# A change to a kernel

A Trainium2 kernel in Tile. Each change is traced through the code before it is run; then its result is given, and at the end why.

## The inputs

From the reference program:

~~~python
D_MODEL = 1024
BATCH = 1
SEQ = 256
DEPTH = 2
RMS_EPS = 1e-6
Q_BLOCK = 128
NEG_INF = -1e30
T5_BUCKETS = 32
T5_MAX_EXACT = T5_BUCKETS // 2
T5_MAX_DISTANCE = 1024
DIFF_HEADS = 4
DIFF_HEAD_DIM = 64
DIFF_QK_WIDTH = DIFF_HEADS * 2 * DIFF_HEAD_DIM
DIFF_V_WIDTH = DIFF_HEADS * 2 * DIFF_HEAD_DIM
MOBA_HEADS = 4
MOBA_HEAD_DIM = 128
MOBA_BLOCK = 256
MOBA_TOPK = 3
MOBA_Q_CHUNK = 32
MOBA_WIDTH = MOBA_HEADS * MOBA_HEAD_DIM
MLA_HEADS = 8
MLA_Q_RANK = 256
MLA_KV_RANK = 128
MLA_NOPE_DIM = 64
MLA_ROPE_DIM = 32
MLA_V_DIM = 64
MLA_WIDTH = MLA_HEADS * MLA_V_DIM
ROPE_THETA = 10000.0
N_BRANCH = 3
BRANCH_WIDTH = 512
N_BIAS_HEADS = DIFF_HEADS + MOBA_HEADS
D_FF = 4 * D_MODEL
IN_SPLITS = (DIFF_QK_WIDTH, DIFF_QK_WIDTH, DIFF_V_WIDTH,
             MOBA_WIDTH, MOBA_WIDTH, MOBA_WIDTH,
             MLA_Q_RANK, MLA_KV_RANK, MLA_ROPE_DIM,
             N_BRANCH * D_MODEL)
IN_OFFSETS = tuple(sum(IN_SPLITS[:i + 1]) for i in range(len(IN_SPLITS) - 1))
def setup_inputs(seed: int = 0) -> dict:
    key = jax.random.key(seed)
    ks = jax.random.split(key, 20)
    def nrm(k, shape, scale):
        return jax.random.normal(k, shape, jnp.float32) * scale
    x = nrm(ks[0], (BATCH, SEQ, D_MODEL), 1.0)
    offsets = jax.random.randint(ks[1], (BATCH, 1), 0, 4096, dtype=jnp.int32)
    positions = offsets + jnp.arange(SEQ, dtype=jnp.int32)[None, :]
    return {
        'x': x,
        'positions': positions,
        'rel_bias': nrm(ks[2], (T5_BUCKETS, N_BIAS_HEADS), 0.5),
        'norm_mix_pre': 1.0 + nrm(ks[3], (DEPTH, D_MODEL), 0.05),
        'norm_mix_post': 1.0 + nrm(ks[4], (DEPTH, D_MODEL), 0.05),
        'norm_mlp_pre': 1.0 + nrm(ks[5], (DEPTH, D_MODEL), 0.05),
        'norm_mlp_post': 1.0 + nrm(ks[6], (DEPTH, D_MODEL), 0.05),
        'w_in': nrm(ks[7], (DEPTH, D_MODEL, D_IN), D_MODEL ** -0.5),
        'diff_lambda': nrm(ks[8], (DEPTH, 4, DIFF_HEAD_DIM), 0.1),
        'diff_subln': 1.0 + nrm(ks[9], (DEPTH, 2 * DIFF_HEAD_DIM), 0.05),
        'mla_q_norm': 1.0 + nrm(ks[10], (DEPTH, MLA_Q_RANK), 0.05),
        'mla_w_uq': nrm(ks[11], (DEPTH, MLA_Q_RANK, MLA_HEADS * (MLA_NOPE_DIM + MLA_ROPE_DIM)), MLA_Q_RANK ** -0.5),
        'mla_kv_norm': 1.0 + nrm(ks[12], (DEPTH, MLA_KV_RANK), 0.05),
        'mla_w_ukv': nrm(ks[13], (DEPTH, MLA_KV_RANK, MLA_HEADS * (MLA_NOPE_DIM + MLA_V_DIM)), MLA_KV_RANK ** -0.5),
        'w_branch': nrm(ks[14], (DEPTH, N_BRANCH, BRANCH_WIDTH, D_MODEL), BRANCH_WIDTH ** -0.5),
        'w_out': nrm(ks[15], (DEPTH, D_MODEL, D_MODEL), D_MODEL ** -0.5),
        'w_up': nrm(ks[16], (DEPTH, D_MODEL, D_FF), D_MODEL ** -0.5),
        'w_down': nrm(ks[17], (DEPTH, D_FF, D_MODEL), D_FF ** -0.5),
    }
def setup_inputs(seed=0):
    import zlib
    import numpy as np
    out = dict(_drawn_inputs(seed))
    spreads = {}
    factors = {'mla_q_norm': 5.9, 'mla_kv_norm': 3.0}
    for name, (base, spread) in spreads.items():
        noise = np.random.default_rng([zlib.crc32(name.encode()), seed]).standard_normal(out[name].shape)
        drawn = base * np.exp(spread * noise) if base else spread * noise
        out[name] = __import__('jax').numpy.asarray(drawn.astype(out[name].dtype))
    for name, factor in factors.items():
        out[name] = (out[name] * factor).astype(out[name].dtype)
    return out
~~~

## The kernel

This version passes the check below.

~~~python
import math
from contextlib import ExitStack
import concourse.bass as bass
import concourse.tile as tile
from concourse import mybir
from concourse.masks import make_identity
from concourse._compat import with_exitstack
F32 = mybir.dt.float32
F32R = mybir.dt.float32r
I32 = mybir.dt.int32
AF = mybir.ActivationFunctionType
OP = mybir.AluOpType
D = 1024
S = 256
DEPTH = 2
KT = D // 128
EPS = 1e-6
NEG = -1e30
D_FF = 4096
OFF = dict(dq=0, dk=512, dv=1024, mq=1536, mk=2048, mv=2560, c=3072, g=3488)
CW = 416
MAGIC = 12582912.0
PI_PARTS = (3.140625, 0.00096893310546875, -1.2814998626708984e-06, 1.979060471057892e-09,
            5.115907697472721e-12)
SIN_COEF = (1.0, -0.1666666716337204, 0.008333330973982811, -0.00019840845197904855,
            2.7524476990947733e-06, -2.3874981991411914e-08)
BUCKET_START = tuple(range(17)) + (21, 27, 35, 46, 59, 77, 99, 128, 166, 216)
@with_exitstack
def trunk(ctx: ExitStack, tc: tile.TileContext, x, positions, rel_bias, norm_mix_pre, norm_mix_post,
          norm_mlp_pre, norm_mlp_post, w_in, diff_lambda, diff_subln, mla_q_norm, mla_w_uq,
          mla_kv_norm, mla_w_ukv, w_branch, w_out, w_up, w_down, onehot, inv_freq, out):
    nc = tc.nc
    PSUM = bass.MemoryType.PSUM
    consts = ctx.enter_context(tc.tile_pool(name="consts", bufs=1))
    raws = ctx.enter_context(tc.tile_pool(name="raws", bufs=4))
    whi = ctx.enter_context(tc.tile_pool(name="whi", bufs=7))
    wlo = ctx.enter_context(tc.tile_pool(name="wlo", bufs=7))
    slab = ctx.enter_context(tc.tile_pool(name="slab", bufs=17))
    gpool = ctx.enter_context(tc.tile_pool(name="gates", bufs=8))
    work = ctx.enter_context(tc.tile_pool(name="work", bufs=9))
    small = ctx.enter_context(tc.tile_pool(name="small", bufs=4))
    dram = ctx.enter_context(tc.tile_pool(name="dram", bufs=1, space=bass.MemoryType.DRAM))
    p_acc = ctx.enter_context(tc.tile_pool(name="pacc", bufs=4, space=PSUM))
    p_mm = ctx.enter_context(tc.tile_pool(name="pmm", bufs=2, space=PSUM))
    p_tr = ctx.enter_context(tc.tile_pool(name="ptr", bufs=2, space=PSUM))
    def slab_tile(shape, name):
        return slab.tile(shape, F32, tag="slab", name=name)
    def slab_r(name):
        return slab.tile([128, 2, 2, 256], F32R, tag="slab", name=name)
    def work_tile(name, n=512):
        return work.tile([128, n], F32, tag="work", name=name)
    def acc_tile(name):
        return p_acc.tile([128, 512], F32, tag="acc", name=name)
    def mm_tile(name):
        return p_mm.tile([128, 512], F32, tag="mm", name=name)
    def tr_tile(name):
        return p_tr.tile([128, 512], F32, tag="tr", name=name)
    def small_tile(name, n=2, bufs=4):
        return small.tile([128, n], F32, tag=name, name=name, bufs=bufs)
    xs = [consts.tile([128, D], F32, name=f"x{t}") for t in range(2)]
    for t in range(2):
        nc.sync.dma_start(xs[t], x[0, t * 128:(t + 1) * 128, :])
    n_rows = 16 + 16 + 4 + 2 + 2
    rows = consts.tile([n_rows, 128], F32, name="rows")
    nc.gpsimd.dma_start(rows[0:16], norm_mix_pre.rearrange("l (k p) -> (l k) p", p=128))
    nc.gpsimd.dma_start(rows[16:32], norm_mlp_pre.rearrange("l (k p) -> (l k) p", p=128))
    nc.gpsimd.dma_start(rows[32:36], mla_q_norm.rearrange("l (k p) -> (l k) p", p=128))
    nc.gpsimd.dma_start(rows[36:38], mla_kv_norm)
    nc.gpsimd.dma_start(rows[38:40], diff_subln)
    ident = consts.tile([128, 128], F32, name="ident")
    make_identity(nc, ident[:])
    halves = consts.tile([128, 8], F32, name="halves")
    nc.gpsimd.memset(halves, -0.5)
    cols = consts.tile([128, n_rows], F32, name="cols")
    def setup_cols():
        p = tr_tile("pcols")
        nc.tensor.transpose(p[:, :n_rows], rows[:], ident[:n_rows, :n_rows])
        nc.vector.tensor_copy(cols, p[:, :n_rows])
    def rpow(o, v, n):
        nc.gpsimd.tensor_tensor(o, v, halves[:, :n], op=OP.pow)
    def split(dst_hi, dst_lo, src):
        nc.scalar.activation(dst_hi, src, AF.Copy)
        nc.vector.tensor_tensor(dst_lo, src, dst_hi.bitcast(F32), op=OP.subtract)
    def chunk(src, nk, c, name, parts=None):
        n = nk * c
        raw = raws.tile([128, 1024], F32, tag="raw", name=f"raw_{name}")
        rv = raw[:, :n].rearrange("p (k c) -> p k c", k=nk)
        nc.sync.dma_start(rv, src)
        hi = whi.tile([128, 1024], F32R, tag="hi", name=f"hi_{name}")
        lo = wlo.tile([128, 1024], F32R, tag="lo", name=f"lo_{name}")
        if parts is None:
            split(hi[:, :n], lo[:, :n], raw[:, :n])
        else:
            at = 0
            for v in parts(raw):
                m = v.shape[1] * v.shape[2]
                o = [t[:, at:at + m].rearrange("p (a b) -> p a b", a=v.shape[1]) for t in (hi, lo)]
                split(o[0], o[1], v)
                at += m
        return [(hi[:, k * c:(k + 1) * c], lo[:, k * c:(k + 1) * c]) for k in range(nk)]
    def wslice(w2d, k0, nk, c0, c):
        return w2d[k0 * 128:(k0 + nk) * 128, c0:c0 + c].rearrange("(k p) c -> p k c", p=128)
    def load_t(w2d, c0, c, name, kts=KT):
        nk = 1024 // c
        r = []
        for k0 in range(0, kts, nk):
            r += chunk(wslice(w2d, k0, nk, c0, c), nk, c, f"{name}_{k0}")
        return r
    def load_f(w2d, c0, name, kts=KT):
        r = []
        for k0 in range(0, kts, 4):
            r += chunk(wslice(w2d, k0, 4, c0, 256), 4, 256, f"{name}_{k0}")
        return [[(h[:, b * 128:(b + 1) * 128], l[:, b * 128:(b + 1) * 128]) for h, l in r] for b in range(2)]
    def mm3(ps, stat, mov, first, last):
        (sh, sl), (mh, ml) = stat, mov
        nc.tensor.matmul(ps, sh, mh, start=first, stop=False)
        nc.tensor.matmul(ps, sh, ml, start=False, stop=False)
        nc.tensor.matmul(ps, sl, mh, start=False, stop=last)
    def mm_group(ps, stats, movs):
        n = len(stats)
        for i in range(n):
            mm3(ps, stats[i], movs[i], i == 0, i == n - 1)
    def toks(act, t):
        return [(h[:, t * 128:(t + 1) * 128], l[:, t * 128:(t + 1) * 128]) for h, l in act]
    def new_act(name):
        return [slab_r(f"{name}{p}") for p in range(4)]
    def act_views(tiles):
        return [(tiles[k // 2][:, 0, k % 2, :], tiles[k // 2][:, 1, k % 2, :]) for k in range(KT)]
    def transpose_in(tiles, t, wcol):
        for half in range(2):
            p = tr_tile("pin")
            for j in range(4):
                k = half * 4 + j
                nc.tensor.transpose(p[:, j * 128:(j + 1) * 128], xs[t][:, k * 128:(k + 1) * 128], ident[:])
            for j in range(4):
                k = half * 4 + j
                hi = tiles[k // 2][:, 0, k % 2, t * 128:(t + 1) * 128]
                lo = tiles[k // 2][:, 1, k % 2, t * 128:(t + 1) * 128]
                src = p[:, j * 128:(j + 1) * 128]
                nc.scalar.activation(hi, src, AF.Copy, scale=cols[:, wcol + k:wcol + k + 1])
                nc.vector.scalar_tensor_tensor(lo, src, cols[:, wcol + k:wcol + k + 1], hi.bitcast(F32),
                                               op0=OP.mult, op1=OP.subtract)
    def mean_square(t, ms):
        junk = work_tile("junk", 1024 // 2)
        parts = small_tile("msp", 2)
        for h in range(2):
            nc.scalar.activation(junk, xs[t][:, h * 512:(h + 1) * 512], AF.Square, scale=1.0 / 32.0,
                                 accum_out=parts[:, h:h + 1])
        nc.vector.tensor_scalar(ms, parts[:, 0:1], parts[:, 1:2], EPS, op0=OP.add, op1=OP.add)
    def load_post(w, l):
        t = consts.tile([128, D], F32, tag="wpost", name="wpost")
        row = w[l]
        nc.sync.dma_start(t, bass.AP(tensor=row.tensor, offset=row.offset, ap=[[0, 128], [1, D]]))
        return t
    def post_norm(t, ps2, wpost, eps_col):
        parts = small_tile("pnp", 2)
        yw = slab_tile([128, D], "yw")
        for h in range(2):
            junk = work_tile("junk")
            nc.scalar.activation(junk, ps2[h][:], AF.Square, scale=1.0 / 32.0, accum_out=parts[:, h:h + 1])
            nc.vector.tensor_tensor(yw[:, h * 512:(h + 1) * 512], ps2[h][:],
                                    wpost[:, h * 512:(h + 1) * 512], op=OP.mult)
        v = small_tile("pnv", 1)
        nc.vector.tensor_scalar(v, parts[:, 0:1], parts[:, 1:2], EPS if eps_col is None else eps_col,
                                op0=OP.add, op1=OP.add)
        q = small_tile("pnq", 1)
        rpow(q, v, 1)
        for h in range(2):
            s = slice(h * 512, (h + 1) * 512)
            nc.vector.scalar_tensor_tensor(xs[t][:, s], yw[:, s], q[:, 0:1], xs[t][:, s],
                                           op0=OP.mult, op1=OP.add)
    bias = consts.tile([128, 9, 256], F32, name="bias")
    rope_c = consts.tile([128, 2, 32], F32, name="rope_c")
    rope_s = consts.tile([128, 2, 32], F32, name="rope_s")
    lam = consts.tile([128, DEPTH], F32, name="lam")
    subc = consts.tile([128, DEPTH], F32, name="subc")
    def setup_bias():
        oh = work_tile("oh", 256)[:32]
        nc.gpsimd.dma_start(oh, onehot)
        tab = consts.tile([32, 8], F32, name="tab")
        nc.gpsimd.dma_start(tab, rel_bias)
        p = tr_tile("pbias")
        nc.tensor.matmul(p[:8, :256], tab[:], oh[:], start=True, stop=True)
        cb = work_tile("cb", 384)[:9]
        nc.gpsimd.memset(cb[:, 0:127], NEG)
        nc.gpsimd.memset(cb[:, 127:384], 0.0)
        nc.vector.tensor_copy(cb[:8, 127:383], p[:8, :256])
        scr = dram.tile([9, 384], F32, name="scr")
        nc.gpsimd.dma_start(scr, cb)
        a = scr[:]
        nc.gpsimd.dma_start(bias, bass.AP(tensor=a.tensor, offset=a.offset,
                                          ap=[[1, 128], [384, 9], [1, 256]]))
    def setup_rope():
        pi = consts.tile([128, 2], I32, name="posi")
        nc.gpsimd.dma_start(pi, positions.rearrange("o (t p) -> p (o t)", p=128))
        fr = consts.tile([128, 16], F32, name="freq")
        nc.gpsimd.dma_start(fr, bass.AP(tensor=inv_freq.tensor, offset=inv_freq.offset, ap=[[0, 128], [1, 16]]))
        pf = consts.tile([128, 2], F32, name="posf")
        nc.vector.tensor_copy(pf, pi)
        def rt(name):
            return consts.tile([128, 2, 2, 16], F32, name=name)
        ang, k, z, y, d = rt("ang"), rt("rk"), rt("rz"), rt("ry"), rt("rd")
        V = nc.vector
        for t in range(2):
            for j in range(2):
                V.tensor_scalar(ang[:, t, j, :], fr, pf[:, t:t + 1], None, op0=OP.mult)
        V.tensor_scalar(k[:, :, 0, :], ang[:, :, 0, :], 1.0 / math.pi, MAGIC, op0=OP.mult, op1=OP.add)
        V.tensor_scalar(k[:, :, 1, :], ang[:, :, 1, :], 1.0 / math.pi, 0.5, op0=OP.mult, op1=OP.add)
        V.tensor_scalar(k[:, :, 1, :], k[:, :, 1, :], MAGIC, None, op0=OP.add)
        V.tensor_scalar(k, k, MAGIC, None, op0=OP.subtract)
        V.tensor_scalar(d, k, 0.5, MAGIC, op0=OP.mult, op1=OP.add)
        V.tensor_scalar(d, d, MAGIC, 2.0, op0=OP.subtract, op1=OP.mult)
        V.tensor_tensor(d, k, d, op=OP.subtract)
        V.tensor_tensor(d, d, d, op=OP.mult)
        V.tensor_scalar(d, d, -2.0, 1.0, op0=OP.mult, op1=OP.add)
        V.tensor_scalar(k[:, :, 1, :], k[:, :, 1, :], 0.5, None, op0=OP.subtract)
        for c in PI_PARTS:
            V.scalar_tensor_tensor(ang, k, -c, ang, op0=OP.mult, op1=OP.add)
        V.tensor_tensor(z, ang, ang, op=OP.mult)
        V.tensor_scalar(y, z, SIN_COEF[5], SIN_COEF[4], op0=OP.mult, op1=OP.add)
        for c in SIN_COEF[3::-1]:
            V.tensor_tensor(y, y, z, op=OP.mult)
            V.tensor_scalar(y, y, c, None, op0=OP.add)
        V.tensor_tensor(y, y, ang, op=OP.mult)
        V.tensor_tensor(y, y, d, op=OP.mult)
        V.tensor_copy(rope_c[:, :, 0:16], y[:, :, 1, :])
        V.tensor_copy(rope_c[:, :, 16:32], y[:, :, 1, :])
        V.tensor_scalar(rope_s[:, :, 0:16], y[:, :, 0, :], -1.0, None, op0=OP.mult)
        V.tensor_copy(rope_s[:, :, 16:32], y[:, :, 0, :])
    def setup_lam():
        lv = work_tile("lamv")
        nc.gpsimd.dma_start(lv, bass.AP(tensor=diff_lambda.tensor, offset=diff_lambda.offset,
                                        ap=[[0, 128], [1, DEPTH * 256]]))
        v4 = lv.rearrange("p (g two d) -> p g two d", two=2, d=64)
        pr = work_tile("lamp", 256)
        pv = pr.rearrange("p (g d) -> p g d", d=64)
        nc.vector.tensor_tensor(pv, v4[:, :, 0, :], v4[:, :, 1, :], op=OP.mult)
        dots = consts.tile([128, 2 * DEPTH], F32, name="dots")
        nc.vector.tensor_reduce(dots, pv, axis=mybir.AxisListType.X, op=OP.add)
        nc.scalar.activation(dots, dots, AF.Exp)
        for l in range(DEPTH):
            li = 0.8 - 0.6 * math.exp(-0.3 * l)
            nc.vector.tensor_scalar(lam[:, l:l + 1], dots[:, 2 * l:2 * l + 1], dots[:, 2 * l + 1:2 * l + 2], li,
                                    op0=OP.subtract, op1=OP.add)
            nc.vector.tensor_scalar(subc[:, l:l + 1], cols[:, 38 + l:39 + l], -(1.0 - li), None, op0=OP.mult)
    last_exp = [None]
    def softmax(ps, brow, tag):
        e = work_tile(f"e{tag}", 384)
        nm = small_tile("nm", 2, 6)
        sm = small_tile("sm", 2, 6)
        for qt, (c0, c1) in enumerate(((0, 128), (128, 384))):
            row = bias[:, brow, 0:c1 - c0]
            back = bass.AP(tensor=row.tensor, offset=row.offset + c1 - c0 - 1, ap=[row.ap[0], [-1, c1 - c0]])
            nc.vector.tensor_tensor_reduce(out=e[:, c0:c1], in0=ps[:, c0:c1], in1=back,
                                           scale=-1.0, scalar=3e38, op0=OP.add, op1=OP.min,
                                           accum_out=nm[:, qt:qt + 1])
            last_exp[0] = nc.scalar.activation(e[:, c0:c1], e[:, c0:c1], AF.Exp, bias=nm[:, qt:qt + 1],
                                               scale=-1.0, accum_out=sm[:, qt:qt + 1])
        return e, sm
    def scores(q, k):
        ps = acc_tile("sc")
        nc.tensor.matmul(ps[:, 0:128], q[:, 0:128], k[:, 0:128], start=True, stop=True)
        nc.tensor.matmul(ps[:, 128:384], q[:, 128:256], k, start=True, stop=True)
        return ps
    def transpose_p(p):
        ps = tr_tile("ppt")
        for j in range(3):
            nc.tensor.transpose(ps[:, j * 128:(j + 1) * 128], p[:, j * 128:(j + 1) * 128], ident[:])
        pt = work_tile("pt", 384)
        nc.scalar.activation(pt, ps[:, :384], AF.Copy)
        return pt
    def normalize_p(e, sm):
        rs = small_tile("rs", 2, 6)
        nc.vector.reciprocal(rs, sm)
        nc.vector.tensor_scalar(e[:, 0:128], e[:, 0:128], rs[:, 0:1], None, op0=OP.mult)
        nc.vector.tensor_scalar(e[:, 128:384], e[:, 128:384], rs[:, 1:2], None, op0=OP.mult)
    def av_f(ps, pt, v0, v1):
        nc.tensor.matmul(ps, v0, pt[:, 0:256], start=True, stop=False)
        nc.tensor.matmul(ps[:, 128:256], v1, pt[:, 256:384], start=False, stop=True)
    tiles = new_act("h")
    w_next = None
    def mixer(l, tiles):
        act = act_views(tiles)
        win = w_in[l]
        ms = small_tile("ms", 2, 2)
        rr = small_tile("rr", 2, 2)
        epst = small_tile("epst", 2, 2)
        rb = consts.tile([128, 256], F32, tag="rb", name="rb", bufs=1)
        wc = []
        for k0 in range(0, KT, 2):
            wc += chunk(wslice(win, k0, 2, OFF['c'], CW), 2, CW, f"c{l}_{k0}")
        pcs = []
        for t in range(2):
            transpose_in(tiles, t, l * KT)
            pc = mm_tile("pc")
            mm_group(pc[:, :CW], toks(act, t), wc)
            pcs.append(pc)
            mean_square(t, ms[:, t:t + 1])
            if l == 0 and t == 0:
                pass
        rpow(rr, ms, 2)
        nc.vector.tensor_scalar(epst, ms, EPS, None, op0=OP.mult)
        cq = slab_r("cq")
        ckv = slab_r("ckv")
        rope = work.tile([128, 2, 9, 32], F32, tag="rope", name="rope", bufs=1)
        cns = []
        for t in range(2):
            pc = pcs[t]
            junk = work_tile("junkc", 384)
            cs = small_tile("cs", 2)
            nc.scalar.activation(junk[:, 0:256], pc[:, 0:256], AF.Square, scale=1.0 / 16.0, accum_out=cs[:, 0:1])
            nc.scalar.activation(junk[:, 256:384], pc[:, 256:384], AF.Square, scale=128.0 ** -0.5,
                                 accum_out=cs[:, 1:2])
            cv = small_tile("cv", 2)
            nc.vector.tensor_scalar(cv, cs, epst[:, t:t + 1], None, op0=OP.add)
            cr = small_tile("cr", 2)
            rpow(cr, cv, 2)
            cn = work_tile("cn", 384)
            nc.scalar.activation(cn[:, 0:256], pc[:, 0:256], AF.Copy, scale=cr[:, 0:1])
            nc.vector.tensor_scalar(cn[:, 256:384], pc[:, 256:384], cr[:, 1:2], None, op0=OP.mult)
            nc.vector.tensor_scalar(rope[:, t, 8, :], pc[:, 384:416], rr[:, t:t + 1], None, op0=OP.mult)
            cns.append(cn)
        prb = tr_tile("prb")
        for t in range(2):
            nc.tensor.transpose(prb[:, t * 128:(t + 1) * 128], rr[:, t:t + 1].to_broadcast([128, 128]), ident[:])
        nc.vector.tensor_copy(rb, prb[:, :256])
        rb2 = rb[:, None, :].to_broadcast([128, 2, 256])
        def v_proj(off, name):
            w = load_t(win, off, 512, f"{name}{l}")
            v = slab_tile([128, 2, 512], name)
            for t in range(2):
                ps = mm_tile(f"p{name}")
                mm_group(ps[:], toks(act, t), w)
                nc.scalar.activation(v[:, t, :], ps[:], AF.Copy, scale=rr[:, t:t + 1])
            return v
        def qk_proj(off_q, off_k, p, scale, name):
            r = slab_tile([128, 2, 2, 256], f"{name}{p}")
            for j, off in ((0, off_q), (1, off_k)):
                w = load_f(win, off + p * 256, f"{name}{l}{p}{j}")
                ps = mm_tile(f"p{name}")
                for b in range(2):
                    mm_group(ps[:, b * 256:(b + 1) * 256], w[b], act)
                nc.vector.scalar_tensor_tensor(r[:, j], ps.rearrange("p (b s) -> p b s", b=2),
                                               scale if j == 0 else 1.0, rb2, op0=OP.mult, op1=OP.mult)
            return r
        def latents():
            for t in range(2):
                cn = cns[t]
                p = tr_tile("pcn")
                for j in range(3):
                    nc.tensor.transpose(p[:, j * 128:(j + 1) * 128], cn[:, j * 128:(j + 1) * 128], ident[:])
                for j, (dst, b, col) in enumerate(((cq, 0, 32 + 2 * l), (cq, 1, 33 + 2 * l), (ckv, 0, 36 + l))):
                    hi = dst[:, 0, b, t * 128:(t + 1) * 128]
                    lo = dst[:, 1, b, t * 128:(t + 1) * 128]
                    src = p[:, j * 128:(j + 1) * 128]
                    nc.scalar.activation(hi, src, AF.Copy, scale=cols[:, col:col + 1])
                    nc.vector.scalar_tensor_tensor(lo, src, cols[:, col:col + 1], hi.bitcast(F32),
                                                   op0=OP.mult, op1=OP.subtract)
        dv = v_proj(OFF['dv'], "dv")
        dqk = [qk_proj(OFF['dq'], OFF['dk'], p, 0.125, "dqk") for p in range(2)]
        if l == 0:
            setup_bias()
            setup_lam()
            setup_rope()
        latents()
        o_a = []
        for p in range(2):
            ot = slab_r(f"oa{p}")
            o_a.append(ot)
            for hh in range(2):
                h = 2 * p + hh
                es = []
                for c in range(2):
                    ps = scores(dqk[p][c * 64:(c + 1) * 64, 0, hh, :], dqk[p][c * 64:(c + 1) * 64, 1, hh, :])
                    es.append(softmax(ps, h, c))
                (e1, s1), (e2, s2) = es
                ratio = small_tile("ratio", 2)
                nc.vector.reciprocal(ratio, s2)
                nc.vector.scalar_tensor_tensor(ratio, ratio, lam[:, l:l + 1], s1, op0=OP.mult, op1=OP.mult)
                se = small_tile("se", 2)
                nc.gpsimd.tensor_tensor(se, s1, s1, op=OP.mult)
                nc.gpsimd.tensor_scalar(se, se, EPS, None, op0=OP.mult)
                for qt, sl in ((0, slice(0, 128)), (1, slice(128, 384))):
                    nc.vector.scalar_tensor_tensor(e1[:, sl], e2[:, sl], ratio[:, qt:qt + 1], e1[:, sl],
                                                   op0=OP.mult, op1=OP.subtract)
                pt = transpose_p(e1)
                po = tr_tile("pod")
                vs = slice(h * 128, (h + 1) * 128)
                nc.tensor.matmul(po[:, 0:128], pt[:, 0:128], dv[:, 0, vs], start=True, stop=True)
                nc.tensor.matmul(po[:, 128:256], pt[:, 128:256], dv[:, 0, vs], start=True, stop=False)
                nc.tensor.matmul(po[:, 128:256], pt[:, 256:384], dv[:, 1, vs], start=False, stop=True)
                os_ = work_tile("os", 256)
                ss = small_tile("ss", 2)
                for qt in range(2):
                    nc.scalar.activation(os_[:, qt * 128:(qt + 1) * 128], po[:, qt * 128:(qt + 1) * 128], AF.Square,
                                         scale=128.0 ** -0.5, accum_out=ss[:, qt:qt + 1])
                nc.gpsimd.tensor_tensor(ss, ss, se, op=OP.add)
                sr = small_tile("sr", 2)
                rpow(sr, ss, 2)
                for qt in range(2):
                    nc.vector.tensor_scalar(os_[:, qt * 128:(qt + 1) * 128], po[:, qt * 128:(qt + 1) * 128],
                                            sr[:, qt:qt + 1], None, op0=OP.mult)
                pt2 = tr_tile("pot")
                for qt in range(2):
                    nc.tensor.transpose(pt2[:, qt * 128:(qt + 1) * 128], os_[:, qt * 128:(qt + 1) * 128], ident[:])
                hi, lo = ot[:, 0, hh, :], ot[:, 1, hh, :]
                nc.scalar.activation(hi, pt2[:, :256], AF.Copy, scale=subc[:, l:l + 1])
                nc.vector.scalar_tensor_tensor(lo, pt2[:, :256], subc[:, l:l + 1], hi.bitcast(F32),
                                               op0=OP.mult, op1=OP.subtract)
        mv = v_proj(OFF['mv'], "mv")
        mqk = [qk_proj(OFF['mq'], OFF['mk'], p, 128.0 ** -0.5, "mqk") for p in range(2)]
        o_b = []
        for p in range(2):
            ot = slab_r(f"ob{p}")
            o_b.append(ot)
            po = acc_tile("pob")
            for hh in range(2):
                h = 2 * p + hh
                e, sm = softmax(scores(mqk[p][:, 0, hh, :], mqk[p][:, 1, hh, :]), 4 + h, 0)
                normalize_p(e, sm)
                pt = transpose_p(e)
                vs = slice(h * 128, (h + 1) * 128)
                av_f(po[:, hh * 256:(hh + 1) * 256], pt, mv[:, 0, vs], mv[:, 1, vs])
            split_out(ot, po)
        uq = []
        for k in range(2):
            uq += chunk(mla_w_uq[l][k * 128:(k + 1) * 128, :].rearrange("p (o c) -> p o c", o=1), 1, 768, f"uq{l}{k}",
                        lambda raw: [raw[:, :768].rearrange("p (h c) -> p h c", c=96)[:, :, 0:64],
                                     raw[:, :768].rearrange("p (h c) -> p h c", c=96)[:, :, 64:96]])
        (ukv,) = chunk(mla_w_ukv[l].rearrange("p (o c) -> p o c", o=1), 1, 1024, f"ukv{l}",
                       lambda raw: [raw.rearrange("p (h c) -> p h c", c=128)[:, :, 0:64],
                                    raw.rearrange("p (h c) -> p h c", c=128)[:, :, 64:128]])
        acq = [(cq[:, 0, j, :], cq[:, 1, j, :]) for j in range(2)]
        akv = [(ckv[:, 0, 0, :], ckv[:, 1, 0, :])]
        sc = 96.0 ** -0.5
        lqk = {(g, par): slab_tile([128, 2, 2, 256], f"lqk{g}{par}") for g in range(2) for par in range(2)}
        def sub(pairs, c0, c):
            return [(h[:, c0:c0 + c], lo[:, c0:c0 + c]) for h, lo in pairs]
        prq = mm_tile("prq")
        for t in range(2):
            mm_group(prq[:, t * 256:(t + 1) * 256], toks(acq, t), sub(uq, 512, 256))
        nc.scalar.activation(rope[:, :, 0:8, :], prq.rearrange("p (t h c) -> p t h c", t=2, c=32), AF.Copy)
        rot = work.tile([128, 2, 9, 32], F32, tag="rot", name="rot", bufs=1)
        for t in range(2):
            ca = rope_c[:, t, None, :].to_broadcast([128, 9, 32])
            s0 = rope_s[:, t, None, 0:16].to_broadcast([128, 9, 16])
            s1 = rope_s[:, t, None, 16:32].to_broadcast([128, 9, 16])
            nc.gpsimd.tensor_tensor(rot[:, t, :, 0:16], rope[:, t, :, 16:32], s0, op=OP.mult)
            nc.gpsimd.tensor_tensor(rot[:, t, :, 16:32], rope[:, t, :, 0:16], s1, op=OP.mult)
            nc.gpsimd.tensor_tensor(rope[:, t], rope[:, t], ca, op=OP.mult)
            nc.gpsimd.tensor_tensor(rot[:, t], rot[:, t], rope[:, t], op=OP.add)
        for g in range(2):
            pq = mm_tile("pqn")
            for j in range(2):
                mm_group(pq[:, j * 256:(j + 1) * 256], sub(uq, (2 * g + j) * 128, 128), acq)
            pk = mm_tile("pkn")
            for j in range(2):
                mm_group(pk[:, j * 256:(j + 1) * 256], sub([ukv], (2 * g + j) * 128, 128), akv)
            for par in range(2):
                qv = pq[par * 64:(par + 1) * 64].rearrange("p (j s) -> p j s", j=2)
                kv = pk[par * 64:(par + 1) * 64].rearrange("p (j s) -> p j s", j=2)
                nc.scalar.activation(lqk[g, par][0:64, 0], qv, AF.Copy, scale=sc)
                nc.vector.tensor_copy(lqk[g, par][0:64, 1], kv)
        vl = slab_tile([128, 2, 512], "vl")
        for t in range(2):
            pv = mm_tile("pvl")
            mm_group(pv[:], toks(akv, t), sub([ukv], 512, 512))
            nc.scalar.activation(vl[:, t, :], pv[:], AF.Copy)
        prt = tr_tile("prt")
        for t in range(2):
            for g in range(2):
                nc.tensor.transpose(prt[:, g * 256 + t * 128:g * 256 + (t + 1) * 128],
                                    rot[:, t, 4 * g:4 * g + 4, :].rearrange("p h c -> p (h c)"), ident[:])
        prk = tr_tile("prk")
        for t in range(2):
            nc.tensor.transpose(prk[:32, t * 128:(t + 1) * 128], rot[:, t, 8, :], ident[:])
        for g in range(2):
            for i in range(4):
                nc.scalar.activation(lqk[g, i % 2][64:96, 0, i // 2, :],
                                     prt[32 * i:32 * i + 32, g * 256:(g + 1) * 256], AF.Copy, scale=sc)
            for par in range(2):
                nc.vector.tensor_copy(lqk[g, par][64:96, 1], prk[:32, None, 0:256].to_broadcast([32, 2, 256]))
        o_c = []
        for p in range(2):
            ot = slab_r(f"oc{p}")
            o_c.append(ot)
            po = acc_tile("poc")
            for hh in range(2):
                pts = []
                for par in range(2):
                    h = 4 * p + 2 * hh + par
                    qk = lqk[p, par]
                    e, sm = softmax(scores(qk[0:96, 0, hh, :], qk[0:96, 1, hh, :]), 8, par)
                    normalize_p(e, sm)
                    pts.append((h, transpose_p(e)))
                for par in range(2):
                    h, pt = pts[par]
                    vs = slice(h * 64, (h + 1) * 64)
                    av_f(po[par * 64:(par + 1) * 64, hh * 256:(hh + 1) * 256], pt, vl[:, 0, vs], vl[:, 1, vs])
            split_out(ot, po)
        sig_after = last_exp[0]
        branches = [[(o[j // 2][:, 0, j % 2, :], o[j // 2][:, 1, j % 2, :]) for j in range(4)] for o in (o_a, o_b, o_c)]
        mixed = new_act("mixed")
        for d in range(4):
            gs = []
            for b in range(3):
                w = load_f(win, OFF['g'] + b * D + d * 256, f"g{l}{b}{d}")
                pg = mm_tile("pg")
                for j in range(2):
                    mm_group(pg[:, j * 256:(j + 1) * 256], w[j], act)
                gt = gpool.tile([128, 2, 256], F32, tag="g", name="g")
                nc.vector.tensor_tensor(gt, pg.rearrange("p (b s) -> p b s", b=2), rb2, op=OP.mult)
                gs.append(gt)
            m = None
            for b in range(3):
                i = nc.scalar.activation(gs[b][:], gs[b][:], AF.Sigmoid)
                tc.add_manual_dep(i.ins, sig_after.ins.name,
                                  mybir.DependencyInfo(mybir.DependencyClass.NoSync, mybir.DependencyReason.DATA),
                                  reason="one activation table at a time")
                w = load_f(w_branch[l, b], d * 256, f"br{l}{b}{d}", kts=4)
                pb = acc_tile("pb")
                for j in range(2):
                    mm_group(pb[:, j * 256:(j + 1) * 256], w[j], branches[b])
                r = work_tile("br")
                nc.vector.tensor_tensor(r, pb[:], gs[b].rearrange("p b s -> p (b s)"), op=OP.mult)
                if m is None:
                    m = r
                else:
                    nc.gpsimd.tensor_tensor(m, m, r, op=OP.add)
            mv_ = m.rearrange("p (b s) -> p b s", b=2)
            nc.scalar.activation(mixed[d][:, 0], mv_, AF.Copy)
            nc.vector.tensor_tensor(mixed[d][:, 1], mv_, mixed[d][:, 0].bitcast(F32), op=OP.subtract)
        wpost = load_post(norm_mix_post, l)
        mact = act_views(mixed)
        out_proj(w_out[l], mact, KT, f"wo{l}", wpost, [None, None])
    def split_out(ot, po):
        v = po.rearrange("p (b s) -> p b s", b=2)
        nc.scalar.activation(ot[:, 0], v, AF.Copy)
        nc.vector.tensor_tensor(ot[:, 1], v, ot[:, 0].bitcast(F32), op=OP.subtract)
    def acc_rows(accs, acts, w, k, t, first, last):
        for h in range(2):
            wh = (w[0][:, h * 512:(h + 1) * 512], w[1][:, h * 512:(h + 1) * 512])
            mm3(accs[t][h][:], toks([acts], t)[0], wh, first, last)
    def out_proj(w2d, act, kts, name, wpost, eps_cols):
        accs = [[acc_tile(f"po{t}{h}") for h in range(2)] for t in range(2)]
        held = []
        for k in range(kts):
            (w,) = chunk(wslice(w2d, k, 1, 0, D), 1, D, f"{name}_{k}")
            if k < kts - 4:
                for t in range(2):
                    acc_rows(accs, act[k], w, k, t, k == 0, False)
            else:
                held.append((k, w))
        for t in range(2):
            for k, w in held:
                acc_rows(accs, act[k], w, k, t, False, k == kts - 1)
            post_norm(t, accs[t], wpost, eps_cols[t])
    def mlp(l, tiles):
        act = act_views(tiles)
        ms = small_tile("ms2", 2, 2)
        ep = small_tile("ep", 2, 2)
        GN = D_FF // 512
        wu = w_up[l]
        us = {}
        def square_split(u, r, n):
            return
        def up(g):
            us[g] = [slab_r(f"u{p}") for p in range(2)]
            if g == 0:
                w = load_t(wu, 0, 512, f"up{l}")
                for t in range(2):
                    transpose_in(tiles, t, 16 + l * KT)
                    ps = mm_tile("pu")
                    mm_group(ps[:], toks(act, t), w)
                    r = work_tile("r")
                    nc.scalar.activation(r, ps[:], AF.Relu)
                    nc.gpsimd.tensor_tensor(r, r, r, op=OP.mult)
                    pt = tr_tile("put")
                    for j in range(4):
                        nc.tensor.transpose(pt[:, j * 128:(j + 1) * 128], r[:, j * 128:(j + 1) * 128], ident[:])
                    for p in range(2):
                        hi = us[g][p][:, 0, :, t * 128:(t + 1) * 128]
                        lo = us[g][p][:, 1, :, t * 128:(t + 1) * 128]
                        src = pt[:, p * 256:(p + 1) * 256].rearrange("p (b s) -> p b s", b=2)
                        nc.scalar.activation(hi, src, AF.Copy)
                        nc.vector.tensor_tensor(lo, src, hi.bitcast(F32), op=OP.subtract)
                    mean_square(t, ms[:, t:t + 1])
                return
            for p in range(2):
                w = load_f(wu, g * 512 + p * 256, f"up{l}{g}{p}")
                ps = mm_tile("pu")
                for j in range(2):
                    mm_group(ps[:, j * 256:(j + 1) * 256], w[j], act)
                r = work_tile("r")
                nc.scalar.activation(r, ps[:], AF.Relu)
                rv = r.rearrange("p (b s) -> p b s", b=2)
                hi, lo = us[g][p][:, 0], us[g][p][:, 1]
                nc.scalar.activation(hi, rv, AF.Square)
                nc.gpsimd.tensor_tensor(r, r, r, op=OP.mult)
                nc.vector.tensor_tensor(lo, rv, hi.bitcast(F32), op=OP.subtract)
        accs = []
        held = []
        wd = w_down[l]
        def down(g):
            if not accs:
                accs.extend([acc_tile(f"pd{t}{h}") for h in range(2)] for t in range(2))
            for j in range(4):
                k = g * 4 + j
                (w,) = chunk(wslice(wd, k, 1, 0, D), 1, D, f"wd{l}_{k}")
                a = (us[g][j // 2][:, 0, j % 2, :], us[g][j // 2][:, 1, j % 2, :])
                if g < GN - 1:
                    for t in range(2):
                        acc_rows(accs, a, w, k, t, k == 0, False)
                else:
                    held.append((k, w, a))
        up(0)
        nc.vector.tensor_tensor(ep, ms, ms, op=OP.mult)
        nc.vector.tensor_scalar(ep, ep, EPS, None, op0=OP.mult)
        wpost = load_post(norm_mlp_post, l)
        for g in range(1, GN):
            up(g)
            down(g - 1)
        down(GN - 1)
        for t in range(2):
            for k, w, a in held:
                acc_rows(accs, a, w, k, t, False, k == D_FF // 128 - 1)
            post_norm(t, accs[t], wpost, ep[:, t:t + 1])
            if l == DEPTH - 1:
                for h in range(2):
                    nc.sync.dma_start(out[0, t * 128:(t + 1) * 128, h * 512:(h + 1) * 512],
                                      xs[t][:, h * 512:(h + 1) * 512])
    setup_cols()
    for l in range(DEPTH):
        if l:
            tiles = new_act("h")
        mixer(l, tiles)
        tiles = new_act("h2")
        mlp(l, tiles)
_INS = ['x', 'positions', 'rel_bias', 'norm_mix_pre', 'norm_mix_post', 'norm_mlp_pre', 'norm_mlp_post',
        'w_in', 'diff_lambda', 'diff_subln', 'mla_q_norm', 'mla_w_uq', 'mla_kv_norm', 'mla_w_ukv',
        'w_branch', 'w_out', 'w_up', 'w_down']
def kernel(**inputs):
    import numpy as _np
    import concourse.bacc as _bacc
    import concourse.tile as _tile
    from concourse import mybir as _mybir
    from concourse.bass_utils import run_bass_kernel_spmd as _run
    onehot = _np.zeros((32, 256), _np.float32)
    for i in range(256):
        onehot[max(b for b, s in enumerate(BUCKET_START) if s <= i), i] = 1.0
    inv_freq = _np.float32(10000.0) ** (-_np.arange(16, dtype=_np.float32) * _np.float32(2.0) / _np.float32(32.0))
    nc = _bacc.Bacc("TRN2", target_bir_lowering=False, num_devices=1)
    arrays, args = {}, []
    for name in _INS + ['onehot', 'inv_freq']:
        a = {'onehot': onehot, 'inv_freq': inv_freq}.get(name)
        if a is None:
            a = _np.ascontiguousarray(inputs[name])
        arrays[f"in_{name}_dram"] = a
        args.append(nc.dram_tensor(f"in_{name}_dram", a.shape, _mybir.dt.from_np(a.dtype), kind="ExternalInput").ap())
    args.append(nc.dram_tensor("out_0_dram", (1, S, D), F32, kind="ExternalOutput").ap())
    with _tile.TileContext(nc, schedule_with_timeline_sim=True) as tc:
        trunk(tc, *args)
    r = _run(nc, [arrays], core_ids=[0])
    return r.results[0]["out_0_dram"]
~~~

## The check

Each version is built for the chip and then run in the instruction-level simulator with its race detector on. The run must end, and the outputs must be finite and agree with the reference within bounds. A version can fail by a data race, a semaphore race, a deadlock, NaN or inf, wrong values, a read of memory that it has not written, or a refusal by the build. The simulator fills memory that was never written with NaN and refuses most reads of bytes that still belong to an earlier tile. Tile gives a tile its slot at its first write; tiles of one tag take their slots in the order in which the code first writes them, while other ready work may be reordered; a deadlock over slots is found when the kernel is built.

## Change 1, to the kernel above

~~~diff
--- before.py
+++ after.py
@@ -6,6 +6,7 @@
 from concourse.masks import make_identity
 from concourse._compat import with_exitstack
 F32 = mybir.dt.float32
+BF16 = mybir.dt.bfloat16
 F32R = mybir.dt.float32r
 I32 = mybir.dt.int32
 AF = mybir.ActivationFunctionType
@@ -33,9 +34,9 @@
     PSUM = bass.MemoryType.PSUM
     consts = ctx.enter_context(tc.tile_pool(name="consts", bufs=1))
     raws = ctx.enter_context(tc.tile_pool(name="raws", bufs=4))
-    whi = ctx.enter_context(tc.tile_pool(name="whi", bufs=7))
-    wlo = ctx.enter_context(tc.tile_pool(name="wlo", bufs=7))
-    slab = ctx.enter_context(tc.tile_pool(name="slab", bufs=17))
+    whi = ctx.enter_context(tc.tile_pool(name="whi", bufs=6))
+    wlo = ctx.enter_context(tc.tile_pool(name="wlo", bufs=6))
+    slab = ctx.enter_context(tc.tile_pool(name="slab", bufs=20))
     gpool = ctx.enter_context(tc.tile_pool(name="gates", bufs=8))
     work = ctx.enter_context(tc.tile_pool(name="work", bufs=9))
     small = ctx.enter_context(tc.tile_pool(name="small", bufs=4))
@@ -60,17 +61,18 @@
     xs = [consts.tile([128, D], F32, name=f"x{t}") for t in range(2)]
     for t in range(2):
         nc.sync.dma_start(xs[t], x[0, t * 128:(t + 1) * 128, :])
-    n_rows = 16 + 16 + 4 + 2 + 2
-    rows = consts.tile([n_rows, 128], F32, name="rows")
-    nc.gpsimd.dma_start(rows[0:16], norm_mix_pre.rearrange("l (k p) -> (l k) p", p=128))
-    nc.gpsimd.dma_start(rows[16:32], norm_mlp_pre.rearrange("l (k p) -> (l k) p", p=128))
-    nc.gpsimd.dma_start(rows[32:36], mla_q_norm.rearrange("l (k p) -> (l k) p", p=128))
-    nc.gpsimd.dma_start(rows[36:38], mla_kv_norm)
-    nc.gpsimd.dma_start(rows[38:40], diff_subln)
     ident = consts.tile([128, 128], F32, name="ident")
     make_identity(nc, ident[:])
     halves = consts.tile([128, 8], F32, name="halves")
     nc.gpsimd.memset(halves, -0.5)
+    n_rows = 16 + 16 + 4 + 2 + 2
+    rows = consts.tile([n_rows, 128], F32, name="rows")
+    nc.scalar.dma_start(rows[0:16], norm_mix_pre.rearrange("l (k p) -> (l k) p", p=128))
+    nc.scalar.dma_start(rows[16:32], norm_mlp_pre.rearrange("l (k p) -> (l k) p", p=128))
+    nc.scalar.dma_start(rows[32:36], mla_q_norm.rearrange("l (k p) -> (l k) p", p=128))
+    nc.scalar.dma_start(rows[36:38], mla_kv_norm)
+    nc.scalar.dma_start(rows[38:40], diff_subln)
+    junk = consts.tile([128, 512], BF16, name="junk")
     cols = consts.tile([128, n_rows], F32, name="cols")
     def setup_cols():
         p = tr_tile("pcols")
@@ -141,14 +143,13 @@
                 nc.vector.scalar_tensor_tensor(lo, src, cols[:, wcol + k:wcol + k + 1], hi.bitcast(F32),
                                                op0=OP.mult, op1=OP.subtract)
     def mean_square(t, ms):
-        junk = work_tile("junk", 1024 // 2)
         parts = small_tile("msp", 2)
         for h in range(2):
             nc.scalar.activation(junk, xs[t][:, h * 512:(h + 1) * 512], AF.Square, scale=1.0 / 32.0,
                                  accum_out=parts[:, h:h + 1])
         nc.vector.tensor_scalar(ms, parts[:, 0:1], parts[:, 1:2], EPS, op0=OP.add, op1=OP.add)
     def load_post(w, l):
-        t = consts.tile([128, D], F32, tag="wpost", name="wpost")
+        t = slab_tile([128, D], "wpost")
         row = w[l]
         nc.sync.dma_start(t, bass.AP(tensor=row.tensor, offset=row.offset, ap=[[0, 128], [1, D]]))
         return t
@@ -156,7 +157,6 @@
         parts = small_tile("pnp", 2)
         yw = slab_tile([128, D], "yw")
         for h in range(2):
-            junk = work_tile("junk")
             nc.scalar.activation(junk, ps2[h][:], AF.Square, scale=1.0 / 32.0, accum_out=parts[:, h:h + 1])
             nc.vector.tensor_tensor(yw[:, h * 512:(h + 1) * 512], ps2[h][:],
                                     wpost[:, h * 512:(h + 1) * 512], op=OP.mult)
@@ -198,7 +198,7 @@
         pf = consts.tile([128, 2], F32, name="posf")
         nc.vector.tensor_copy(pf, pi)
         def rt(name):
-            return consts.tile([128, 2, 2, 16], F32, name=name)
+            return work_tile(name, 64).rearrange("p (t j f) -> p t j f", t=2, j=2)
         ang, k, z, y, d = rt("ang"), rt("rk"), rt("rz"), rt("ry"), rt("rd")
         V = nc.vector
         for t in range(2):
@@ -306,7 +306,6 @@
         cns = []
         for t in range(2):
             pc = pcs[t]
-            junk = work_tile("junkc", 384)
             cs = small_tile("cs", 2)
             nc.scalar.activation(junk[:, 0:256], pc[:, 0:256], AF.Square, scale=1.0 / 16.0, accum_out=cs[:, 0:1])
             nc.scalar.activation(junk[:, 256:384], pc[:, 256:384], AF.Square, scale=128.0 ** -0.5,
@@ -433,7 +432,7 @@
         acq = [(cq[:, 0, j, :], cq[:, 1, j, :]) for j in range(2)]
         akv = [(ckv[:, 0, 0, :], ckv[:, 1, 0, :])]
         sc = 96.0 ** -0.5
-        lqk = {(g, par): slab_tile([128, 2, 2, 256], f"lqk{g}{par}") for g in range(2) for par in range(2)}
+        lqk = {}
         def sub(pairs, c0, c):
             return [(h[:, c0:c0 + c], lo[:, c0:c0 + c]) for h, lo in pairs]
         prq = mm_tile("prq")
@@ -449,7 +448,24 @@
             nc.gpsimd.tensor_tensor(rot[:, t, :, 16:32], rope[:, t, :, 0:16], s1, op=OP.mult)
             nc.gpsimd.tensor_tensor(rope[:, t], rope[:, t], ca, op=OP.mult)
             nc.gpsimd.tensor_tensor(rot[:, t], rot[:, t], rope[:, t], op=OP.add)
-        for g in range(2):
+        vl = slab_tile([128, 2, 512], "vl")
+        for t in range(2):
+            pv = mm_tile("pvl")
+            mm_group(pv[:], toks(akv, t), sub([ukv], 512, 512))
+            nc.scalar.activation(vl[:, t, :], pv[:], AF.Copy)
+        prt = tr_tile("prt")
+        for t in range(2):
+            for g in range(2):
+                nc.tensor.transpose(prt[:, g * 256 + t * 128:g * 256 + (t + 1) * 128],
+                                    rot[:, t, 4 * g:4 * g + 4, :].rearrange("p h c -> p (h c)"), ident[:])
+        prk = tr_tile("prk")
+        for t in range(2):
+            nc.tensor.transpose(prk[:32, t * 128:(t + 1) * 128], rot[:, t, 8, :], ident[:])
+        o_c = []
+        for p in range(2):
+            g = p
+            for par in range(2):
+                lqk[g, par] = slab_tile([128, 2, 2, 256], f"lqk{g}{par}")
             pq = mm_tile("pqn")
             for j in range(2):
                 mm_group(pq[:, j * 256:(j + 1) * 256], sub(uq, (2 * g + j) * 128, 128), acq)
@@ -461,27 +477,11 @@
                 kv = pk[par * 64:(par + 1) * 64].rearrange("p (j s) -> p j s", j=2)
                 nc.scalar.activation(lqk[g, par][0:64, 0], qv, AF.Copy, scale=sc)
                 nc.vector.tensor_copy(lqk[g, par][0:64, 1], kv)
-        vl = slab_tile([128, 2, 512], "vl")
-        for t in range(2):
-            pv = mm_tile("pvl")
-            mm_group(pv[:], toks(akv, t), sub([ukv], 512, 512))
-            nc.scalar.activation(vl[:, t, :], pv[:], AF.Copy)
-        prt = tr_tile("prt")
-        for t in range(2):
-            for g in range(2):
-                nc.tensor.transpose(prt[:, g * 256 + t * 128:g * 256 + (t + 1) * 128],
-                                    rot[:, t, 4 * g:4 * g + 4, :].rearrange("p h c -> p (h c)"), ident[:])
-        prk = tr_tile("prk")
-        for t in range(2):
-            nc.tensor.transpose(prk[:32, t * 128:(t + 1) * 128], rot[:, t, 8, :], ident[:])
-        for g in range(2):
             for i in range(4):
                 nc.scalar.activation(lqk[g, i % 2][64:96, 0, i // 2, :],
                                      prt[32 * i:32 * i + 32, g * 256:(g + 1) * 256], AF.Copy, scale=sc)
             for par in range(2):
                 nc.vector.tensor_copy(lqk[g, par][64:96, 1], prk[:32, None, 0:256].to_broadcast([32, 2, 256]))
-        o_c = []
-        for p in range(2):
             ot = slab_r(f"oc{p}")
             o_c.append(ot)
             po = acc_tile("poc")
~~~

### Trace

1. The hunks in order.
- `BF16` is named.
- Pools: `whi` and `wlo` go from 7 to 6 slots, `slab` from 17 to 20.
- The five `rows` DMAs move from `nc.gpsimd` to `nc.scalar`. One `junk` [128, 512] bf16 tile joins `consts`.
- `mean_square`, `post_norm` and the `cs` block write the shared `junk` instead of `work` tiles.
- `wpost` moves from `consts` to tag `slab`.
- `ang, k, z, y, d` move from `consts` to tag `work`.
- `lqk` becomes an empty dict.
- `vl`, `prt` and `prk` move ahead of the nope projections. `pq`, `pk`, the `lqk` tiles and the copies out of `prt`/`prk` move inside the `for p` attention loop. Tags touched: `tr` (2 slots), `mm` (2), `acc` (4), `slab`.

2. SBUF space, in bytes per partition. `whi` and `wlo` each lose 4096, together -8192. `slab` gains 3 × 4096 = +12288. `wpost` leaves `consts`: -4096. The five rope tiles leave: 5 × 256 = -1280. `junk` adds 512 × 2 = +1024. The `work` slot stays 2048, set by the 512-column tiles. The net is -256, so the total is below that of the kernel above.

3. The `rows` DMAs. Source and destination are both fp32, with no cast, accumulate or transpose. The Trainium skill, "DMA: Bandwidth & Descriptors", ties cast and accumulate to GpSimd and gives plain transfers to SP/ACT, so a plain copy from ACT is legal. Rows 0:16, 16:32, 32:36, 36:38 and 38:40 cover all 40 before `nc.tensor.transpose(p[:, :n_rows], rows[:], ...)` reads them.

4. The shared `junk`. Only ScalarE writes it and nothing reads it; Tile orders the repeated writes. The widths 512, 0:256 and 256:384 fit 512 columns. Does the bf16 output spoil the sums? The Trainium skill, "ScalarE activation tables: per-element evaluation and per-set limits", states that the accumulator adds the fp32 results, and `parts` and `cs` are F32 tiles. Whether the builder objects to a bf16 `out` beside `accum_out` is not shown by any printed line.

5. `work` slots in `setup_rope`. `cns[0]` and `cns[1]` are live until `latents()`, which is traced after it. The five new tiles make 7. `cb`, `lv` and `pr` are released by readers that need no rope tile. 7 is within 9. First writes come in the order `ang`, `k`, `d`, `z`, `y`. `ang` is filled for all (t, j), and both halves `k[:, :, 0, :]` and `k[:, :, 1, :]` are written before `V.tensor_scalar(k, k, MAGIC, ...)` reads the whole. `d`, `z`, `y` are written whole.

6. `whi`/`wlo` at 6 slots. How many chunks must be live together? `wc`: 4. `load_t` with c = 512: nk = 2, 4 chunks. `load_f`: 2. `held` in `out_proj` and `mlp`: 4. MLA: `uq` 2 plus `ukv` 1 = 3, now held until the p = 1 projections, and no chunk is requested between them and the gates. The largest need is 4.

7. `slab` at 20 slots. At p = 1 of the MLA loop: `tiles` 4, `o_a` 2, `o_b` 2, `cq`, `ckv`, `vl` 3, `lqk` at most 4, `o_c` 2, total 17. In `out_proj`: `mixed` 4, `wpost`, two `yw`, then the 4 `h2` tiles, 11 at most once the branch tiles are done. In `mlp`: 4 + `us` for two groups 4 + `wpost` + `yw` 2. No count reaches 20.

8. Tag `tr`: `p_tr = ... bufs=2`. The first writes in code order in the new MLA block are:
- `prt`, by four transposes: slot 0.
- `prk`, by two transposes: slot 1.
- `ppt` in `transpose_p`, for p = 0, hh = 0, par = 0, h = 0: the third tile.

In the kernel above, the `for g in range(2)` loop finished all eight reads of `prt` and all four reads of `prk` before `o_c = []`, so both slots could be released ahead of the first `ppt`.

9. Last readers after the change. Trip p = 0 reads `prt[32 * i:32 * i + 32, 0:256]` for i = 0..3 and `prk[:32, None, 0:256]` twice. Trip p = 1 reads `prt[..., 256:512]` and `prk` again, writing `lqk[1, 0]` and `lqk[1, 1]`. Both `tr` slots therefore stay taken until the p = 1 copies finish, while the four `ppt` tiles of p = 0 (h = 0..3) are traced before them. Can the p = 1 copies run ahead, as other ready work may?

10. What the p = 1 copies need. Their data, `prt` and `prk`, is ready. Their destinations need `slab` slots, and the tag's order of first writes is:
- `lqk00`, `lqk01`: `nc.scalar.activation(lqk[g, par][0:64, 0], qv, ...)` at g = 0.
- `oc0`: `ot = slab_r(f"oc{p}")` does not write it. Its first write is `nc.scalar.activation(ot[:, 0], v, AF.Copy)` in `split_out(ot, po)`, at the end of trip p = 0.
- `lqk10`, `lqk11`: at g = 1.
- `oc1`.

So `lqk10` cannot be first written before `oc0`, however many of the 20 slots are free.

11. Closing the chain.
- `oc0`'s first write reads `po` of p = 0.
- `po` is written by `av_f(po[par * 64:...], pt, ...)`, which reads `pt`.
- `pt` comes from `nc.scalar.activation(pt, ps[:, :384], AF.Copy)`, which reads `ppt`.
- `ppt` needs a `tr` slot, held by `prt` and `prk`.
- Releasing either needs its p = 1 reads, and every one writes `lqk10` or `lqk11`.
- Those tiles follow `oc0` in the tag order.

Neither slot escapes: `prt` is read into both tiles (i % 2 = 0, 1), and `prk` likewise (par = 0, 1). The chain returns to its start already in layer 0, at h = 0, and it depends on no timing.

12. The rest of the moved block. Tag `mm`: `prq`, two `pvl`, then `pqn` and `pkn` per trip; the `qv`/`kv` copies read the last two, which fit the 2 slots. Tag `acc`: `poc` plus the `sc` tiles, each released by its `tensor_tensor_reduce` pair, fits 4. Indices: `g = p` keeps `(2 * g + j) * 128` at 0, 128 for p = 0 and 256, 384 for p = 1. Partitions 0:64 and 64:96 of both planes of `lqk[p, par]` are written before `qk[0:96, ...]` is read. `vl` needs only `akv` and `ukv`, both written earlier.

13. Weighing. Space, the DMA move, `work`, weight and `slab` counts and indices all close. The bf16 `junk` is left as an unseen builder question only. The cycle of steps 8 to 11, two `tr` slots held by `prt` and `prk` against `ppt`, tied through the `slab` order `oc0` before `lqk10`, holds on every schedule. A deadlock over slots is found when the kernel is built, so the forecast is that the build stops with a deadlock before any simulation.

Verdict before the run: it deadlocks (chance of passing: 4 in 100).

### Result

The version deadlocked.

~~~text
DeadlockException: Deadlock detected!
Tile ppt_1454 (needed by I-1455, InstMatmult from kernel.py::268) is waiting for a slot of tag 'tr' of pool 'ptr' (bufs=2); all of that tag's slots are held by prk_1403, prt_1398.
Tile pg_1670 (needed by I-1671, InstMatmult from kernel.py::118) is waiting for a slot of tag 'mm' of pool 'pmm' (bufs=2); all of that tag's slots are held by pkn_1545, pqn_1532.
Tile hi_br000_0_1850 (needed by I-1852, InstActivation from kernel.py::84) is waiting for a slot of tag 'hi' of pool 'whi' (bufs=6); all of that tag's slots are held by hi_g000_0_1660, hi_g000_4_1666, hi_g010_0_1723, hi_g010_4_1729, hi_g020_0_1786, hi_g020_4_1792.
Tile raw_g001_4_1959 (needed by I-1960, InstDMACopy from kernel.py::90) is waiting for a slot of tag 'raw' of pool 'raws' (bufs=4); all of that tag's slots are held by raw_br000_0_1848, raw_br010_0_1882, raw_br020_0_1917, raw_g001_0_1953.
If the tiles on a line above must be live at the same time, raise bufs= for their tag or give some of them another tag.
  line 661, in kernel: with _tile.TileContext(nc, schedule_with_timeline_sim=True) as tc:
~~~

## Trying a fix

Steps 8 to 11 found this fault: on the message's first line ppt_1454 waits for tag 'tr' (bufs=2), held by prk_1403 and prt_1398. Its second line's pqn_1532 and pkn_1545 are the p = 1 projections, stuck behind the same lqk10. A repair must read prt and prk out before any ppt.

~~~diff
--- before.py
+++ after.py
@@ -462,9 +462,15 @@
         for t in range(2):
             nc.tensor.transpose(prk[:32, t * 128:(t + 1) * 128], rot[:, t, 8, :], ident[:])
+        for g in range(2):
+            for par in range(2):
+                lqk[g, par] = slab_tile([128, 2, 2, 256], f"lqk{g}{par}")
+            for i in range(4):
+                nc.scalar.activation(lqk[g, i % 2][64:96, 0, i // 2, :],
+                                     prt[32 * i:32 * i + 32, g * 256:(g + 1) * 256], AF.Copy, scale=sc)
+            for par in range(2):
+                nc.vector.tensor_copy(lqk[g, par][64:96, 1], prk[:32, None, 0:256].to_broadcast([32, 2, 256]))
         o_c = []
         for p in range(2):
             g = p
-            for par in range(2):
-                lqk[g, par] = slab_tile([128, 2, 2, 256], f"lqk{g}{par}")
             pq = mm_tile("pqn")
             for j in range(2):
@@ -478,9 +484,4 @@
                 nc.scalar.activation(lqk[g, par][0:64, 0], qv, AF.Copy, scale=sc)
                 nc.vector.tensor_copy(lqk[g, par][0:64, 1], kv)
-            for i in range(4):
-                nc.scalar.activation(lqk[g, i % 2][64:96, 0, i // 2, :],
-                                     prt[32 * i:32 * i + 32, g * 256:(g + 1) * 256], AF.Copy, scale=sc)
-            for par in range(2):
-                nc.vector.tensor_copy(lqk[g, par][64:96, 1], prk[:32, None, 0:256].to_broadcast([32, 2, 256]))
             ot = slab_r(f"oc{p}")
             o_c.append(ot)
~~~

All four lqk tiles are now first written before oc0, and every read of prt and prk precedes the first ppt, so both tr slots come free. The nope projections stay inside the loop and write tiles already placed. The slab count is still 17 of 20 at p = 1, or 18 if mv and mqk are not yet released when the lqk tiles are placed. No space is added. The main remaining risk is the bf16 junk beside accum_out, which the deadlock may have hidden. Chance of passing: 87 in 100.

The patched version passed the check.

The run confirms the patch as a cure, though the patched version was not run on a chip. It gives up the per-trip placing of the `lqk` tiles: all four are live together again, while the nope projections stay in the loop. "A repair must read prt and prk out before any ppt" is too strict: the `ppt` tiles of the first two branches precede both, and `ppt` waits for one slot, not two.

## Why change 1 failed

The deciding rule is the check's stated one, not a skill page's: tiles of one tag are first written in code order. `lqk10` and `lqk11` therefore follow `oc0` in tag `slab`, and the copies that would free tag `tr` cannot run early. The message prints no `slab` line, so this link comes from the code.

In the original kernel all 12 copies stood before `o_c = []` and needed no `ppt` traced after them.

No program is built.

On a chip. The build stops while the instructions are being ordered, so no program exists and nothing reaches a chip.

The trace in hindsight. No try bears against the trace's forecast. Step 10 decided it: it saw that `ot = slab_r(f"oc{p}")` writes nothing. Step 4 left the bf16 `junk` beside `accum_out` to unseen builder behaviour. The patched version keeps it, along with the pool sizes, the ScalarE `rows` DMAs and the `work` rope tiles, so the build and simulator accept these. The trace named no second fault, and the run showed none.

To carry over. When reads of a tile move later in the code, count against `bufs` the tiles of its tag that stay live until those reads, with any that are first written in between. Then test whether those reads can run early: list what their inputs need, and where their destinations stand in their tag's order of first writes.
